# A change to a kernel

A Trainium2 kernel in Tile for eight cores. Each change is traced through the code before it is run; then its result is given, and at the end why.

## The inputs

From the reference program:

~~~python
D_MODEL = 2048
BATCH = 1
SEQ = 256
DEPTH = 2
SB_HEADS = 8
SB_HEAD_DIM = 128
SB_WIDTH = SB_HEADS * SB_HEAD_DIM
SB_BLOCK = 128
RW_HEAD_DIM = 64
RW_WIDTH = D_MODEL - SB_WIDTH
RW_HEADS = RW_WIDTH // RW_HEAD_DIM
RW_DECAY_LORA = 64
RW_AAA_LORA = 64
RW_GATE_LORA = 160
RW_LORA = RW_DECAY_LORA + RW_AAA_LORA + RW_GATE_LORA
RW_SHIFTED = 3 * RW_WIDTH + RW_LORA
EVEN_IN = 3 * SB_WIDTH + RW_SHIFTED
RW_GN_EPS = 64e-5
GLA_HEADS = 4
GLA_KEY = D_MODEL // 2
GLA_VAL = D_MODEL
GLA_DK = GLA_KEY // GLA_HEADS
GLA_DV = GLA_VAL // GLA_HEADS
GLA_GATE_RANK = 16
GLA_TAU = 16.0
GLA_CHUNK = 64
ODD_IN = 2 * GLA_KEY + 2 * GLA_VAL + GLA_GATE_RANK
D_FF = 5632
CONV_W = 3
N_EVEN = (DEPTH + 1) // 2
N_ODD = DEPTH // 2
DN_ALPHA = (2 * DEPTH) ** 0.25
DN_BETA = (8 * DEPTH) ** -0.25
LN_EPS = 1e-5
kernel_name = "hybrid_stickbreak_rwkv7_gla_convffn_deepnorm"
~~~

The reference program's inputs, by name, type and shape, before any split over the cores:

~~~text
x: bfloat16 [1, 256, 2048]
even_w_in: bfloat16 [1, 2048, 6432]
even_shift_mu: bfloat16 [1, 3360]
rw_w0: bfloat16 [1, 1024]
rw_w2: bfloat16 [1, 64, 1024]
rw_a0: bfloat16 [1, 1024]
rw_a2: bfloat16 [1, 64, 1024]
rw_g2: bfloat16 [1, 160, 1024]
rw_k_k: bfloat16 [1, 1024]
rw_k_a: bfloat16 [1, 1024]
rw_r_k: bfloat16 [1, 16, 64]
rw_gn_g: bfloat16 [1, 1024]
rw_gn_b: bfloat16 [1, 1024]
even_w_out: bfloat16 [1, 2048, 2048]
odd_w_in: bfloat16 [1, 2048, 6160]
gla_gate_w2: bfloat16 [1, 16, 1024]
gla_gate_b: bfloat16 [1, 1024]
gla_r_b: bfloat16 [1, 2048]
gla_gn_g: bfloat16 [1, 2048]
gla_gn_b: bfloat16 [1, 2048]
odd_w_out: bfloat16 [1, 2048, 2048]
ln_mix_g: bfloat16 [2, 2048]
ln_mix_b: bfloat16 [2, 2048]
ln_ffn_g: bfloat16 [2, 2048]
ln_ffn_b: bfloat16 [2, 2048]
ffn_w_up: bfloat16 [2, 2048, 11264]
ffn_conv_w: bfloat16 [2, 3, 5632]
ffn_conv_b: bfloat16 [2, 5632]
ffn_w_down: bfloat16 [2, 5632, 2048]
~~~

## The kernel

This version passes the check below. Parts that the changes do not touch are left out, as marked.

~~~python
import math
import ml_dtypes
import numpy as np
import concourse.bass as bass
from concourse import mybir
AF = mybir.ActivationFunctionType
ALU = mybir.AluOpType
BF = mybir.dt.bfloat16
F32 = mybir.dt.float32
T = 128
D = 2048
GROUPS = [list(range(8))]
# ... lines 13 to 17 left out
    row = (None, CORES)
# ... lines 19 to 27 left out
def _constants():
    i = np.arange(128)[:, None]
    t = np.arange(128)[None, :]
    ident = (i == t).astype(np.float32)
    strict = (i < t).astype(np.float32)
    incl = (i <= t).astype(np.float32)
    mask4 = np.concatenate([strict, incl, strict, incl], 1)
# ... lines 35 to 38 left out
    tri = (i >= t).astype(np.float32)
    ones = np.ones((128, 128), np.float32)
    neg = np.concatenate([np.zeros((128, 128), np.float32), np.where(i < t, 0.0, -1e30)], 1)
    bd = (i // 64 == t // 64).astype(np.float32)
# ... lines 43 to 47 left out
def kernel(tc, ins, outs):
    nc = tc.nc
    V, A, P = nc.vector, nc.scalar, nc.gpsimd
# ... lines 51 to 53 left out
    from contextlib import ExitStack
    with ExitStack() as es:
        wp = es.enter_context(tc.sbuf_pool(name="weights", bufs=1))
# ... lines 57 to 65 stand in the diff
        def load(dst, src):
            ins_ = nc.sync.dma_start(out=dst, in_=src)
            if len(paced) >= 3:
                tc.add_manual_dep(ins_.ins, paced[-3].ins.name,
                                  mybir.DependencyInfo(mybir.DependencyClass.Sync, mybir.DependencyReason.DATA),
                                  reason="pace weight loads")
            paced.append(ins_)
            return ins_
        A.preload_act_table_set(LNEXP)
        c1, c2 = _constants()
        c1d, c2d = nc.inline_tensor(c1, name="cst_a"), nc.inline_tensor(c2, name="cst_b")
# ... lines 77 to 81 left out
        ident = sp.tile([128, 128], BF, name="ident")
        cst = sp.tile([128, c2.shape[1]], BF, name="cst")
        sel = sp.tile([8, 128], F32, name="sel")
# ... lines 85 to 102 left out
        at = [0, 0]
        def rowload(key, n, src, width=128, q=None, late=True):
# ... lines 105 to 112 left out
        for key in ("rw_w0", "rw_a0", "rw_k_k", "rw_k_a", "rw_gn_g", "rw_gn_b"):
# ... lines 114 to 116 left out
        for key in ("gla_r_b", "gla_gn_g", "gla_gn_b"):
# ... lines 118 to 125 left out
        gtok = {}
        for i, key in enumerate(("ln_mix_g", "ln_ffn_g", "ln_mix_b", "ln_ffn_b")):
            nc.gpsimd.dma_start(out=lnrows[i * 32:i * 32 + 32, :], in_=ins[key][:, :].rearrange("l (a p) -> (l a) p", p=128))
            gtok[key] = sp.tile([128, 2, 256], BF, name=f"tok_{key}")
# ... lines 130 to 133 left out
        def kload(dst, src):
            src = src.rearrange("(a p) n -> p a n", p=128)
            a = dst.shape[1]
            step = max(1, min(a, 1536 // dst.shape[2]))
            for i in range(0, a, step):
                e = min(a, i + step)
                load(dst[:, i:e], src[:, i:e])
        w_l = wp.tile([128, 16, 288], BF, name="w_l", tag="ga")
        w_g = [wp.tile([128, 2, 16, 128], BF, name=f"w_g{i}", tag=f"g{i}") for i in range(3)]
        w_rkv = [w_g[0][:, 0], w_g[0][:, 1], w_g[1][:, 0]]
# ... lines 144 to 150 stand in the diff
        V.memset(w2p[:], 0.0)
        V.memset(a2p[:], 0.0)
# ... lines 153 to 155 left out
        nc.gpsimd.dma_start(out=g2p[:, 0, :], in_=ins["rw_g2"][0, 0:128, :])
        nc.gpsimd.dma_start(out=g2p[0:32, 1, :], in_=ins["rw_g2"][0, 128:160, :])
# ... lines 158 to 163 stand in the diff
        w_out = []
        up = []
        mixw = []
        def mix_columns(layer):
            for q in range(4):
                V.tensor_copy(mixw[layer][:, q * 4:q * 4 + 4, :].rearrange("p k (g c) -> p k g c", g=2),
                              up[layer][q][:].rearrange("p k (g c) -> p k g c", g=2)[:, :, :, 640:704])
        down = []
        def load_out(name, layer):
            w = wp.tile([128, 2, D], BF, name=f"w_out{layer}", tag="out")
            for a in range(2):
                src = ins[name][0, a * 128:a * 128 + 128, :] if layer else ins[name][0, bass.ds(pid * 128 + a * 1024, 128), :]
# ... lines 176 to 188 left out
            dn = wp.tile([128, 6, D], BF, name=f"down{layer}", tag="down")
# ... lines 190 to 202 left out
        o_q = wp.tile([128, 16, 256], BF, name="o_q", tag="ga")
# ... lines 204 to 213 left out
        for key, n in (("mask4", 512), ("lv", 896), ("tri", 128), ("ones", 128), ("neg", 256), ("bd", 128), ("bd64", 128), ("cen", 128), ("grp", 128)):
# ... lines 215 to 218 left out
        reset = sp.tile([128, 256], F32, name="reset")
# ... lines 220 to 222 left out
        eps = sp.tile([128, 3], F32, name="eps")
# ... lines 224 to 228 left out
        def transpose_x(j):
            for half in range(2):
                pt = mx(BF)
                for k in range(8):
                    nc.tensor.transpose(pt[:, k * 128:k * 128 + 128], xtok[j][:, (half * 8 + k) * 128:(half * 8 + k) * 128 + 128], ident[:])
                for e in range(2):
                    dst = xT[j][:, half * 8 + e * 4:half * 8 + e * 4 + 4, :]
                    src = pt[:, e * 512:e * 512 + 512].rearrange("p (k t) -> p k t", k=4)
# ... lines 237 to 244 left out
        def load_params(late):
            n = (NR1, NR2)[late]
            pt = mx(BF)
            nc.tensor.transpose(pt[:, 0:n], (rows1, rows2)[late][:], ident[0:n, 0:n])
            V.tensor_copy(prms[late][:], pt[:, 0:n])
            if late:
                pl = mx(BF)
                nc.tensor.transpose(pl[:, 0:128], lnrows[:], ident[:])
                V.tensor_scalar(lnp[:, 0:64], pl[:, 0:64], math.sqrt(2.0), None, op0=ALU.mult)
                V.tensor_copy(lnp[:, 64:128], pl[:, 64:128])
                for t in gtok.values():
                    P.tensor_copy(t[32:64], t[0:32])
                    P.tensor_copy(t[64:128], t[0:64])
        load_params(0)
        transpose_x(1)
        def pc(key, i=0):
            late, a0 = col[key]
            return prms[late][:, a0 + i:a0 + i + 1]
        identf = sp.tile([128, 128], F32, name="identf")
        V.tensor_copy(identf[:], ident[:])
        grp = sp.tile([128, 128], F32, name="grp")
        V.tensor_copy(grp[:], c["grp"])
        onem = sp.tile([128, 6], F32, name="onem")
# ... lines 268 to 275 stand in the diff
        def allgather(j, dst, src, pattern):
            with tc.collective(replica_groups=GROUPS, shared_outs=[dst], sems=1, stream=f"s{j}") as cc:
# ... lines 278 to 288 stand in the diff
        ubt = st([128, 6, 2 + 2 * T], BF, "ub", tag="gb")
# ... lines 290 to 294 left out
        vtp = [st([128, 2, 128], BF, f"vtp{j}") for j in range(2)]
# ... lines 296 to 303 left out
        oloc = [st([128, 2, T], BF, f"oloc{j}") for j in range(2)]
# ... lines 305 to 310 stand in the diff
            V.scalar_tensor_tensor(dst, ub[i][0:npart, t0:t0 + T], prm[0:npart, i:i + 1], um[0:npart], op0=ALU.mult, op1=ALU.add)
        def even_rw_in(j):
            R = RW[j]
            xs = lambda k: xT[j][:, k, :]
            lx = st([128, 3, T], F32, f"lx{j}")
            for i, (a, b) in enumerate(((0, 128), (128, 256), (256, 288))):
                p = acc()
# ... lines 318 to 323 stand in the diff
            V.tensor_scalar(ci[0:32, 2, :], lx[0:32, 2, :], -1.0, 40.0, op0=ALU.mult, op1=ALU.min)
            th = st([128, T], BF, f"th{j}")
            V.tensor_copy(th[64:128, :], lx[64:128, 0, :])
            A.activation(ci[:], ci[:], AF.Exp)
            A.activation(ci[:], ci[:], AF.Ln, bias=1.0)
            A.activation(ci[0:64, 0, :], ci[0:64, 0, :], AF.Exp, scale=-1.0)
            sgb = st([128, 2, T], BF, f"sgb{j}")
# ... lines 331 to 340 stand in the diff
            mm(pw[:, 2 * T:3 * T], g2p[:, 0, :], sgb[:, 0, :], True, False)
            mm(pw[:, 2 * T:3 * T], g2p[:, 1, :], sgb[:, 1, :], False, True)
            sw = st([128, 2, T], F32, f"sw{j}")
            V.tensor_scalar(sw[:, 0, :], pw[:, 0:T], pc("rw_w0"), -40.0, op0=ALU.add, op1=ALU.max)
            V.tensor_scalar(sw[:, 1, :], pw[:, T:2 * T], pc("rw_a0"), -40.0, op0=ALU.add, op1=ALU.max)
# ... lines 346 to 350 left out
            S = st([128, 1 + T], F32, f"cs{j}")
            V.memset(S[:, 0:1], 0.0)
            V.tensor_tensor_scan(S[:, 1:], onef[:], sw[:, 0, :], 0.0, op0=ALU.mult, op1=ALU.add)
            bias = st([128, 2], F32, f"bias{j}")
            V.tensor_scalar(bias[:, 0:1], S[:, 64:65], LAM, None, op0=ALU.mult)
            V.tensor_scalar(bias[:, 1:2], S[:, 64:65], -LAM, None, op0=ALU.mult)
            EP = st([128, 1 + T], F32, f"ep{j}")
# ... lines 358 to 417 stand in the diff
            ct = lambda l: st([128, 2, T], BF, "ct", bufs=2)
            def level_mask(l):
                C = ct(l)
                V.tensor_tensor(C[:], LT, lv[:, l:l + 1, :].to_broadcast([128, 2, T]), op=ALU.mult)
                return C
            TT = st([128, 2, T], BF, "tt", bufs=3)
            Tn = st([128, 2, T], BF, "tn", bufs=2)
# ... lines 425 to 435 stand in the diff
                if l < 6:
# ... lines 437 to 442 stand in the diff
                    Tn2 = st([128, 2, T], BF, "tn", bufs=2)
                    p2 = mx()
                    for h in range(2):
                        mm(p2[:, h * T:h * T + T], TT[:, h, :], X[:, h, :], True, False)
                        mm(p2[:, h * T:h * T + T], TT[:, h, :], ident[:], False, True)
                for h in range(2):
                    mm(p1[:, h * T:h * T + T], X[:, h, :], TT[:, h, :])
                if l < 6:
                    A.copy(Tn2[:], p2[:, 0:256].rearrange("p (h t) -> p h t", h=2))
                    Tn = Tn2
                V.tensor_tensor(TT2[:], p1[:, 0:256].rearrange("p (h t) -> p h t", h=2), TT[:], op=ALU.add)
# ... lines 454 to 462 stand in the diff
            for h in range(2):
# ... lines 464 to 475 stand in the diff
                    mm(pst[:, 0:128], R["kbt"][:, 1, :], utp[j][:, h, :], False, h == 1)
                R["pst"] = st([128, 128], F32, "pstate")
                V.tensor_scalar(R["pst"][:], pst[:, 0:128], R["EP"][:, T:T + 1], None, op0=ALU.mult)
            py = mx()
            if j == 1:
                mm(py[:, 0:T], stBD[:], AR[:, 1, :], True, False)
            for h in range(2):
                mm(py[:, 0:T], vtp[j][:, h, :], PM[:, h, 3, :], j == 0 and h == 0, False)
# ... lines 484 to 493 stand in the diff
            lnexp(rs[:], pv[:, 0:T], -0.5, eps[:, 1:2])
            yn = st([128, T], F32, f"yn{j}")
            V.tensor_tensor(yn[:], pcn[:, 0:T], rs[:], op=ALU.mult)
            V.scalar_tensor_tensor(yn[:], yn[:], pc("rw_gn_g"), R["bonus"][:], op0=ALU.mult, op1=ALU.add)
            V.scalar_tensor_tensor(oloc[j][:, 1, :], yn[:], pc("rw_gn_b"), R["g"][:], op0=ALU.add, op1=ALU.mult)
        def rw_state():
            for h in range(2):
                q = slice(64 * h, 64 * h + 64)
# ... lines 502 to 517 stand in the diff
            for s in range(j + 1):
                mm(pz[:, s * T:s * T + T], sbk[:, s * T:s * T + T], qT[:])
            z = st([128, 2 * T], F32, f"sz{j}", tag=f"lx{j}")
            V.scalar_tensor_tensor(z[:, 0:W], pz[:, 0:W], 128 ** -0.5, neg, op0=ALU.mult, op1=ALU.add)
            l = st([128, 2 * T], F32, f"sl{j}", tag=f"cin{j}")
# ... lines 523 to 530 stand in the diff
                mm(pf[:, 0:T], c["ones"], s_[:, T:2 * T], False, True)
                mm(pf[:, T:2 * T], c["tri"], s_[:, T:2 * T])
            else:
                mm(pf[:, 0:T], c["tri"], s_[:, 0:T])
# ... lines 535 to 544 stand in the diff
                (recv,) = cc.sems
                inc = cc.remote_dma_broadcast_einops(dst[:], src, remote_sem=recv, op=ALU.add, sizes=dict(t=16, g=8),
# ... lines 547 to 564 stand in the diff
            s1 = st([1, 256], F32, f"s1{j}", tag=f"var{j}")
            V.tensor_copy(s1[:], p[0:1, 0:256])
            s8 = st([8, 256], F32, f"s8{j}")
            allgather(j, s8[:], s1[:], "R p f -> S (R p) f")
            return s8
        I32 = mybir.dt.int32
        def normalize(j, z, s8, weights):
            pm = mx()
            mm(pm[:, 0:1], s8[:, 0:T], weights[:, 0:1])
            mm(pm[:, 1:2], s8[:, T:2 * T], weights[:, 0:1])
            w = st([128, 8], F32, f"nw{j}")
            V.tensor_copy(w[:, 0:2], pm[:, 0:2])
            V.scalar_tensor_tensor(w[:, 2:3], w[:, 0:1], w[:, 0:1], w[:, 1:2], op0=ALU.mult, op1=ALU.subtract)
# ... lines 578 to 586 stand in the diff
            zc = st([128, 2, T], F32, f"zc{j}", tag=f"zb{j}")
            V.tensor_tensor(zc[:], z[:], pb[:, 0:T].unsqueeze(1).to_broadcast([128, 2, T]), op=ALU.subtract)
            V.tensor_tensor(zc[:], zc[:], pb[:, T:2 * T].unsqueeze(1).to_broadcast([128, 2, T]), op=ALU.mult)
            return zc
        def layernorm(j, part, which, layer, last=False):
            z = st([128, 256], F32, f"tz{j}", tag=f"lnz{j}")
            sm = st([128, 2], F32, f"tsm{j}")
# ... lines 594 to 599 stand in the diff
            w = st([128, 8], F32, f"tw{j}")
            nv, y, t, rs, nm = (w[:, i:i + 1] for i in range(5))
            V.tensor_scalar(nv, mean, mean, pm[:, 1:2], op0=ALU.mult, op1=ALU.subtract)
            V.tensor_scalar(nv, nv, 0.0, -1e-5, op0=ALU.min, op1=ALU.add)
            V.tensor_scalar(y.bitcast(I32), nv.bitcast(I32), -0.5, float(0x5F3759DF - 0x40000000 - 0x400000), op0=ALU.mult, op1=ALU.add)
            for _ in range(2):
                V.scalar_tensor_tensor(t, y, y, nv, op0=ALU.mult, op1=ALU.mult)
                V.tensor_scalar(y, t, 1.5, y, op0=ALU.add, op1=ALU.mult)
# ... lines 608 to 622 stand in the diff
            V.tensor_tensor(hg[:].rearrange("p t (g n) -> p t g n", n=2), pt[:, 0:256].rearrange("p (n t g) -> p t g n", n=2, g=8),
                            gain.rearrange("p t (g n) -> p t g n", n=2), op=ALU.mult)
            hb = st([128, 16, 16], BF, f"hb{j}")
            V.tensor_tensor(hb[:], hg[:], shift, op=ALU.add)
            g = gather(j, hb[:].rearrange("p t a -> p (t a)"))
# ... lines 628 to 635 left out
        def gather(j, src):
            dst = st([128, 8, 256], BF, f"big{j}", bufs=1)
            allgather(j, dst[:], src, "R p f -> S p R f")
            return dst
        def tokens(g):
# ... lines 641 to 656 stand in the diff
                    proj(p[:, 0:T], lambda k: up[layer][k // 4][:, k % 4, i * 128:i * 128 + 128], hs)
                    proj(p[:, T:2 * T], lambda k: up[layer][k // 4][:, k % 4, 704 + i * 128:704 + i * 128 + 128], hs)
                    cw = [pc(("cw", layer, w), i) for w in range(3)]
                    cb = pc(("cb", layer), i)
                else:
                    proj(p[:, 0:T], lambda k: mixw[layer][:, k, :], hs)
                    cw = [pc("cwr", layer * 3 + w) for w in range(3)]
                    cb = pc("cbr", layer)
                q = slice(0, m)
                u = p[q, T:2 * T]
                if i == 5:
                    ux = st([64, T], F32, f"ux{j}", bufs=2, tag=f"um{j}")
                    A.copy(ux[:], p[64:128, 0:T])
                    u = ux[:]
                A.copy(gb[q, i, 2 + t0:2 + t0 + T], p[q, 0:T])
                ct = st([128, T], F32, f"cv{j}", bufs=2, tag=f"um{j}")
                A.activation(ct[q], p[q, 0:T], AF.Identity, scale=cw[2][q], bias=cb[q])
                V.scalar_tensor_tensor(ct[q], gb[q, i, 1 + t0:1 + t0 + T], cw[1][q], ct[q], op0=ALU.mult, op1=ALU.add)
# ... lines 675 to 681 stand in the diff
        gst = sp.tile([128, 2, 256], BF, name="gst")
        def gla(j, g):
            hs = tokens(g)
            pd = acc()
# ... lines 686 to 691 stand in the diff
                mm(pg[:, n * T:n * T + T], gw2[:, n * 128:n * 128 + 128], dg[:])
            for n in range(2):
                V.tensor_scalar(la[:, n, :], pg[:, n * T:n * T + T], pc("gate_b", n), None, op0=ALU.add)
# ... lines 695 to 700 left out
            b = st([128, 2, T], F32, f"gb_{j}", tag=f"sw{j}")
            V.tensor_tensor_scan(b[:].rearrange("p n t -> p (n t)"), reset[:], la[:].rearrange("p n t -> p (n t)"), 0.0, op0=ALU.mult, op1=ALU.add)
            ep = st([128, 2, T], F32, f"gep{j}", tag=f"pm{j}")
# ... lines 704 to 713 stand in the diff
            ki = st([128, 2, T], BF, f"ki{j}", tag=f"rw_r{j}")
            kx = st([128, 2, T], BF, f"gkx{j}", tag=f"nkk{j}")
            v3 = lambda p: p[:, 0:256].rearrange("p (n t) -> p n t", n=2)
            V.scalar_tensor_tensor(qd[:], v3(pq), 256 ** -0.5, ep[:], op0=ALU.mult, op1=ALU.mult)
            V.tensor_tensor(ki[:], v3(pk), en[:], op=ALU.mult)
# ... lines 719 to 728 stand in the diff
            pa2 = mx()
            for n in range(2):
                mm(pa2[:, 0:64], kx[:, n, :], qd[:, n, 64:128], n == 0, n == 1)
            incl = c["mask4"][:, 128:256]
            V.tensor_tensor(attT[j][0:64, 0:64], pa[0:64, 0:64], incl[0:64, 0:64], op=ALU.mult)
            V.tensor_tensor(attT[j][:, 64:128], pa2[:, 0:64], incl[:, 64:128], op=ALU.mult)
# ... lines 735 to 753 stand in the diff
                if j == 1:
                    for m in range(2):
# ... lines 756 to 762 stand in the diff
            rb = st([128, 2, T], F32, f"rb{j}", tag=f"cin{j}")
            sg = st([128, 2, T], F32, f"sg{j}", tag=f"lx{j}")
            for n in range(2):
                V.tensor_scalar(rb[:, n, :], pr[:, n * T:n * T + T], pc("gla_r_b", n), None, op0=ALU.add)
            V.tensor_scalar(sg[:], rb[:], -1.0, 40.0, op0=ALU.mult, op1=ALU.min)
            A.preload_act_table_set(LNEXP)
            A.activation(sg[:], sg[:], AF.Exp)
# ... lines 770 to 819 stand in the diff
~~~

## The check

Each version is built for the chip and then run in the instruction-level simulator with its race detector on. The run must end, and the outputs must be finite and agree with the reference within bounds. A version can fail by a data race, a semaphore race, a deadlock, NaN or inf, wrong values, a read of memory that it has not written, or a refusal by the build. The simulator fills memory that was never written with NaN and refuses most reads of bytes that still belong to an earlier tile. Tile gives a tile its slot at its first write; tiles of one tag take their slots in the order in which the code first writes them, while other ready work may be reordered; a deadlock over slots is found when the kernel is built.

## Change 1, to the kernel above

~~~diff
--- before.py
+++ after.py
@@ -57,9 +57,9 @@
         sp = es.enter_context(tc.sbuf_pool(name="acts", bufs=1))
         ps = es.enter_context(tc.psum_pool(name="psum", bufs=1))
         def acc():
-            return ps.tile([128, 512], F32, name="acc", tag="acc", bufs=3)
+            return ps.tile([128, 512], F32, name="acc", tag="acc", bufs=4)
         def mx(dt=F32):
-            return ps.tile([128, 512 if dt == F32 else 1024], dt, name="mx" if dt == F32 else "mxb", tag="mx", bufs=5)
+            return ps.tile([128, 512 if dt == F32 else 1024], dt, name="mx" if dt == F32 else "mxb", tag="mx", bufs=4)
         def st(shape, dt=F32, name="t", bufs=1, tag=None):
             return sp.tile(shape, dt, name=name, tag=tag or name, bufs=bufs)
         paced = []
@@ -144,7 +144,6 @@
         w_qkv = [w_g[1][:, 1], w_g[2][:, 0], w_g[2][:, 1]]
         for hh in range(2):
             kload(w_l[:, hh * 8:hh * 8 + 8], wi[0, hh * 1024:hh * 1024 + 1024, 6144:6432])
-        load(cst[:], c2d[:, :])
         w2p = sp.tile([128, 128], BF, name="w2p")
         a2p = sp.tile([128, 128], BF, name="a2p")
         g2p = sp.tile([128, 2, 128], BF, name="g2p")
@@ -158,6 +157,8 @@
         for i in (1, 0, 2):
             for hh in range(2):
                 kload(w_rkv[i][:, hh * 8:hh * 8 + 8], wi[0, hh * 1024:hh * 1024 + 1024, bass.ds(pid * 128 + (3072 + i * 1024), 128)])
+            if i == 1:
+                load(cst[:], c2d[:, :])
         for i in range(3):
             for hh in range(2):
                 kload(w_qkv[i][:, hh * 8:hh * 8 + 8], wi[0, hh * 1024:hh * 1024 + 1024, bass.ds(pid * 128 + i * 1024, 128)])
@@ -268,8 +269,14 @@
         V.tensor_scalar(onem[:], prm[:, 0:6], -1.0, 1.0, op0=ALU.mult, op1=ALU.add)
         onek = sp.tile([128, 1], F32, name="onek")
         V.tensor_scalar(onek[:], pc("rw_k_a"), -1.0, 1.0, op0=ALU.mult, op1=ALU.add)
+        spent = [0.0]
+        done = set()
         def mm(o, lhsT, rhs, start=True, stop=True):
+            spent[0] += math.prod(rhs.shape[1:]) * (0.5e-3 if rhs.dtype == BF else 2e-3)
             nc.tensor.matmul(o, lhsT, rhs, start=start, stop=stop)
+        def flip(o, in_):
+            spent[0] += 0.066
+            nc.tensor.transpose(o, in_, ident[:])
         def proj(o, w, rhs, n=16):
             for k in range(n):
                 mm(o, w(k), rhs(k), k == 0, k == n - 1)
@@ -278,11 +285,6 @@
                 (recv,) = cc.sems
                 inc = cc.remote_dma_broadcast_einops(dst, src, remote_sem=recv, repeat=pattern)
                 cc.wait_inc(recv, inc, acquire=[dst])
-        def reducescatter(j, dst, src):
-            with tc.collective(replica_groups=GROUPS, shared_outs=[dst], shared_ins=[src], sems=1, stream=f"s{j}") as cc:
-                (recv,) = cc.sems
-                inc = cc.remote_dma_broadcast_einops(dst, src, remote_sem=recv, reduce="R p S f -> S p f", op=ALU.add)
-                cc.wait_inc(recv, inc, acquire=[dst], acquire_for_writing=[src])
         def lnexp(dst, src, scale, bias, pre=1.0):
             A.activation(dst, src, AF.Ln, bias=bias, scale=pre)
             A.activation(dst, dst, AF.Exp, scale=scale)
@@ -305,6 +307,7 @@
         RW = [{} for _ in range(2)]
         def shifted(j, i, ps_ap, dst, npart=128):
             t0 = j * T
+            done.add(f"sh{i}{j}")
             A.copy(ub[i][0:npart, 1 + t0:1 + t0 + T], ps_ap)
             um = st([128, T], F32, f"um{j}", bufs=2)
             A.activation(um[0:npart], ps_ap, AF.Identity, scale=onem[0:npart, i:i + 1])
@@ -318,6 +321,7 @@
                 n = b - a
                 proj(p[0:n, 0:T], lambda k: w_l[:, k, a:b], xs)
                 shifted(j, 3 + i, p[0:n, 0:T], lx[0:n, i, :], n)
+                yield 0.0
             ci = cin[j]
             V.tensor_scalar(ci[0:64, 0, :], lx[0:64, 0, :], -2.0, 40.0, op0=ALU.mult, op1=ALU.min)
             V.tensor_scalar(ci[:, 1, :], lx[:, 1, :], -1.0, 40.0, op0=ALU.mult, op1=ALU.min)
@@ -331,10 +335,80 @@
             A.activation(sgb[:], ci[:, 1:3, :], AF.Exp, scale=-1.0)
             V.tensor_scalar(th[0:64, :], ci[0:64, 0, :], 2.0, -1.0, op0=ALU.mult, op1=ALU.add)
             for key, i in (("k", 1), ("r", 0), ("v", 2)):
+                yield ("at", {"k": 15.8, "r": 20.5, "v": 23.5}[key])
+                if j:
+                    yield ("wait", f"sh{i}0")
                 p = acc()
                 proj(p[:, 0:T], lambda k: w_rkv[i][:, k, :], xs)
                 R[key] = st([128, T], BF if key == "v" else F32, f"rw_{key}{j}")
                 shifted(j, i, p[:, 0:T], R[key][:])
+                if key != "k":
+                    continue
+                kx = st([128, T], F32, f"kx{j}", tag=f"yn{j}")
+                V.tensor_scalar(kx[:], R["k"][:], pc("rw_k_k"), None, op0=ALU.mult)
+                sq = st([128, T], BF, f"sq{j}")
+                A.activation(sq[:], R["k"][:], AF.Square, scale=pc("rw_k_k"))
+                yield 1.1
+                pn = mx()
+                mm(pn[:, 0:T], c["bd"], sq[:])
+                rs = st([128, T], F32, f"rs{j}")
+                V.tensor_scalar(rs[:], pn[:, 0:T], 1e-24, None, op0=ALU.max)
+                A.activation(rs[:], rs[:], AF.Ln, scale=1e6)
+                A.activation(rs[:], rs[:], AF.Exp, scale=-0.5, bias=eps[:, 2:3])
+                nkk = st([128, T], F32, f"nkk{j}")
+                V.scalar_tensor_tensor(nkk[:], kx[:], -1.0, rs[:], op0=ALU.mult, op1=ALU.mult)
+                yield from decay(j, th, sgb)
+                sw = R["sw"]
+                k2 = st([128, T], F32, f"k2{j}")
+                V.tensor_scalar(k2[:], sw[:, 1, :], pc("rw_k_a"), onek[:], op0=ALU.mult, op1=ALU.add)
+                V.tensor_tensor(k2[:], k2[:], R["k"][:], op=ALU.mult)
+                b = st([128, T], F32, f"rwb{j}")
+                V.scalar_tensor_tensor(b[:], nkk[:], -1.0, sw[:, 1, :], op0=ALU.mult, op1=ALU.mult)
+                EP, EN = R["EP"], R["EN"]
+                AR = st([128, 2, T], BF, f"ar{j}")
+                V.tensor_tensor(AR[:, 0, :], nkk[:], EP[:, 0:T], op=ALU.mult)
+                Bt = st([128, T], BF, f"bt{j}")
+                Kt = st([128, T], BF, f"kt{j}")
+                V.tensor_tensor(Bt[:], b[:], EN[:], op=ALU.mult)
+                V.tensor_tensor(Kt[:], k2[:], EN[:], op=ALU.mult)
+                PM = st([128, 2, 4, T], BF, f"pm{j}")
+                R.update(AR=AR, Bt=Bt, Kt=Kt, PM=PM)
+                yield 2.6
+                p2 = mx()
+                for h in range(2):
+                    q = slice(64 * h, 64 * h + 64)
+                    mm(p2[:, h * 256:h * 256 + 128], Bt[q, :], AR[q, 0, :])
+                    mm(p2[:, h * 256 + 128:h * 256 + 256], Kt[q, :], AR[q, 0, :])
+                V.tensor_tensor(PM[:, :, 0:3:2, :], p2[:].rearrange("p (h a t) -> p h a t", h=2, a=2),
+                                c["mask4"][:, 0:128].unsqueeze(1).unsqueeze(1).to_broadcast([128, 2, 2, T]), op=ALU.mult)
+                done.add(f"tri{j}")
+            V.tensor_tensor(AR[:, 1, :], R["r"][:], EP[:, 1:], op=ALU.mult)
+            rk = st([128, T], BF, f"rk{j}")
+            V.scalar_tensor_tensor(rk[:], R["r"][:], pc("rw_r_k"), k2[:], op0=ALU.mult, op1=ALU.mult)
+            yield 1.2
+            p2 = mx()
+            for h in range(2):
+                q = slice(64 * h, 64 * h + 64)
+                mm(p2[:, h * 256:h * 256 + 128], Bt[q, :], AR[q, 1, :])
+                mm(p2[:, h * 256 + 128:h * 256 + 256], Kt[q, :], AR[q, 1, :])
+            V.tensor_tensor(PM[:, :, 1:4:2, :], p2[:].rearrange("p (h a t) -> p h a t", h=2, a=2),
+                            c["mask4"][:, 128:256].unsqueeze(1).unsqueeze(1).to_broadcast([128, 2, 2, T]), op=ALU.mult)
+            pb = mx()
+            mm(pb[:, 0:T], c["bd"], rk[:])
+            R["bonus"] = st([128, T], BF, f"bon{j}")
+            V.tensor_tensor(R["bonus"][:], pb[:, 0:T], R["v"][:], op=ALU.mult)
+            pt = mx(BF)
+            flip(pt[:, 0:128], R["v"][:])
+            if j == 0:
+                flip(pt[:, 128:256], Kt[:])
+                flip(pt[:, 256:384], Bt[:])
+                R["kbt"] = st([128, 2, 128], BF, "kbt")
+                A.copy(R["kbt"][:], pt[:, 128:384].rearrange("p (a k) -> p a k", a=2))
+            for h in range(2):
+                A.copy(vtp[j][:, h, 64 * h:64 * h + 64], pt[:, 64 * h:64 * h + 64])
+            done.add(f"rwin{j}")
+        def decay(j, th, sgb):
+            R = RW[j]
             pw = mx()
             mm(pw[:, 0:T], w2p[:], th[:])
             mm(pw[:, T:2 * T], a2p[:], th[:])
@@ -358,60 +432,13 @@
             A.activation(EP[:], S[:], AF.Exp, scale=-LAM, bias=bias[:, 0:1])
             EN = st([128, T], F32, f"en{j}", tag=f"grs{j}")
             A.activation(EN[:], S[:, 1:], AF.Exp, scale=LAM, bias=bias[:, 1:2])
-            R["EP"] = EP
+            R.update(EP=EP, EN=EN, sw=sw)
             if j == 1:
                 R["em"] = st([128, 1], F32, "em")
                 A.activation(R["em"][:], S[:, 64:65], AF.Exp, scale=-LAM)
-            kx = st([128, T], F32, f"kx{j}", tag=f"yn{j}")
-            V.tensor_scalar(kx[:], R["k"][:], pc("rw_k_k"), None, op0=ALU.mult)
-            sq = st([128, T], BF, f"sq{j}")
-            A.activation(sq[:], R["k"][:], AF.Square, scale=pc("rw_k_k"))
-            pn = mx()
-            mm(pn[:, 0:T], c["bd"], sq[:])
-            rs = st([128, T], F32, f"rs{j}")
-            V.tensor_scalar(rs[:], pn[:, 0:T], 1e-24, None, op0=ALU.max)
-            A.activation(rs[:], rs[:], AF.Ln, scale=1e6)
-            A.activation(rs[:], rs[:], AF.Exp, scale=-0.5, bias=eps[:, 2:3])
-            nkk = st([128, T], F32, f"nkk{j}")
-            V.scalar_tensor_tensor(nkk[:], kx[:], -1.0, rs[:], op0=ALU.mult, op1=ALU.mult)
-            k2 = st([128, T], F32, f"k2{j}")
-            V.tensor_scalar(k2[:], sw[:, 1, :], pc("rw_k_a"), onek[:], op0=ALU.mult, op1=ALU.add)
-            V.tensor_tensor(k2[:], k2[:], R["k"][:], op=ALU.mult)
-            b = st([128, T], F32, f"rwb{j}")
-            V.scalar_tensor_tensor(b[:], nkk[:], -1.0, sw[:, 1, :], op0=ALU.mult, op1=ALU.mult)
-            AR = st([128, 2, T], BF, f"ar{j}")
-            V.tensor_tensor(AR[:, 0, :], nkk[:], EP[:, 0:T], op=ALU.mult)
-            V.tensor_tensor(AR[:, 1, :], R["r"][:], EP[:, 1:], op=ALU.mult)
-            Bt = st([128, T], BF, f"bt{j}")
-            Kt = st([128, T], BF, f"kt{j}")
-            V.tensor_tensor(Bt[:], b[:], EN[:], op=ALU.mult)
-            V.tensor_tensor(Kt[:], k2[:], EN[:], op=ALU.mult)
-            rk = st([128, T], BF, f"rk{j}")
-            V.scalar_tensor_tensor(rk[:], R["r"][:], pc("rw_r_k"), k2[:], op0=ALU.mult, op1=ALU.mult)
-            pb = mx()
-            mm(pb[:, 0:T], c["bd"], rk[:])
-            R["bonus"] = st([128, T], BF, f"bon{j}")
-            V.tensor_tensor(R["bonus"][:], pb[:, 0:T], R["v"][:], op=ALU.mult)
-            R.update(AR=AR, Bt=Bt, Kt=Kt)
-            PM = st([128, 2, 4, T], BF, f"pm{j}")
-            for h in range(2):
-                q = slice(64 * h, 64 * h + 64)
-                p4 = mx()
-                ar = AR[q].rearrange("p a t -> p (a t)")
-                mm(p4[:, 0:256], Bt[q, :], ar)
-                mm(p4[:, 256:512], Kt[q, :], ar)
-                V.tensor_tensor(PM[:, h].rearrange("p a t -> p (a t)"), p4[:], c["mask4"], op=ALU.mult)
-            R["PM"] = PM
-            pt = mx(BF)
-            nc.tensor.transpose(pt[:, 0:128], R["v"][:], ident[:])
-            if j == 0:
-                nc.tensor.transpose(pt[:, 128:256], Kt[:], ident[:])
-                nc.tensor.transpose(pt[:, 256:384], Bt[:], ident[:])
-                R["kbt"] = st([128, 2, 128], BF, "kbt")
-                A.copy(R["kbt"][:], pt[:, 128:384].rearrange("p (a k) -> p a k", a=2))
-            for h in range(2):
-                A.copy(vtp[j][:, h, 64 * h:64 * h + 64], pt[:, 64 * h:64 * h + 64])
+            yield 0.0
         def rw_inverse(j):
+            yield ("wait", f"tri{j}")
             R = RW[j]
             LT = R["PM"][:, :, 0, :]
             lv = c["lv"].rearrange("p (l t) -> p l t", l=7)
@@ -425,11 +452,13 @@
             C0 = level_mask(0)
             V.tensor_tensor(TT[:], C0[:], ident[:].unsqueeze(1).to_broadcast([128, 2, T]), op=ALU.add)
             CT = level_mask(1)
+            yield 1.2
             pt = mx(BF)
             for h in range(2):
-                nc.tensor.transpose(pt[:, h * 128:h * 128 + 128], TT[:, h, :], ident[:])
+                flip(pt[:, h * 128:h * 128 + 128], TT[:, h, :])
             A.copy(Tn[:], pt[:, 0:256].rearrange("p (h t) -> p h t", h=2))
             for l in range(1, 7):
+                yield 0.55
                 px = mx()
                 for h in range(2):
                     mm(px[:, h * T:h * T + T], CT[:, h, :], Tn[:, h, :])
@@ -437,6 +466,7 @@
                     CTn = level_mask(l + 1)
                 X = st([128, 2, T], BF, "xx", bufs=2)
                 V.tensor_copy(X[:], px[:, 0:256].rearrange("p (h t) -> p h t", h=2))
+                yield 0.55
                 p1 = mx()
                 TT2 = st([128, 2, T], BF, "tt", bufs=3)
                 if l < 6:
@@ -454,9 +484,15 @@
                 TT = TT2
                 CT = CTn
             R["TT"] = TT
+            done.add(f"inv{j}")
         def rw_out(j):
+            yield ("wait", f"rwin{j}")
             R = RW[j]
             PM, AR = R["PM"], R["AR"]
+            if j == 1:
+                yield ("wait", "out0")
+                rw_state()
+            yield 0.6
             pz = mx()
             if j == 1:
                 mm(pz[:, 0:128], AR[:, 0, :], stBD[:], True, False)
@@ -464,12 +500,16 @@
                 mm(pz[:, 64 * h:64 * h + 64], PM[:, h, 2, :], vtp[j][:, h, 64 * h:64 * h + 64], j == 0, j == 0 or h == 1)
             Z = st([128, 128], BF, f"z{j}")
             V.tensor_copy(Z[:], pz[:, 0:128])
+            yield ("wait", f"inv{j}")
+            yield 0.55
             pu = mx()
             for h in range(2):
                 mm(pu[:, 64 * h:64 * h + 64], R["TT"][:, h, :], Z[:, 64 * h:64 * h + 64])
             V.tensor_copy(utp[j][:, 0, 0:64], pu[:, 0:64])
             A.copy(utp[j][:, 1, 64:128], pu[:, 64:128])
+            yield 0.55
             if j == 0:
+                done.add("out0")
                 pst = mx()
                 for h in range(2):
                     mm(pst[:, 0:128], R["kbt"][:, 0, :], vtp[j][:, h, :], h == 0, False)
@@ -484,10 +524,12 @@
                 mm(py[:, 0:T], utp[j][:, h, :], PM[:, h, 1, :], False, h == 1)
             y = st([128, T], BF, f"y{j}")
             A.copy(y[:], py[:, 0:T])
+            yield 0.5
             pcn = mx()
             mm(pcn[:, 0:T], c["cen"], y[:])
             ysq = st([128, T], BF, f"ysq{j}")
             A.activation(ysq[:], pcn[:, 0:T], AF.Square)
+            yield 0.5
             pv = mx()
             mm(pv[:, 0:T], c["bd64"], ysq[:])
             rs = st([128, T], F32, f"grs{j}")
@@ -502,16 +544,22 @@
                 V.tensor_scalar(stBD[q, q], RW[0]["pst"][q, q], RW[1]["em"][q, :], None, op0=ALU.mult)
         def sb_block(j):
             xs = lambda k: xT[j][:, k, :]
+            yield ("at", 26.3)
             pq = acc()
             proj(pq[:, 0:T], lambda k: w_qkv[0][:, k, :], xs)
             qT = st([128, T], BF, f"sbq{j}")
             A.copy(qT[:], pq[:, 0:T])
+            yield ("at", 29.3)
             pk = acc()
             proj(pk[:, 0:T], lambda k: w_qkv[1][:, k, :], xs)
             V.tensor_copy(sbk[:, j * T:(j + 1) * T], pk[:, 0:T])
+            yield ("at", 32.3)
+            if j == 1:
+                yield ("wait", "sbkv0")
             pv = acc()
             proj(pv[:, 0:T], xs, lambda k: w_qkv[2][:, k, :])
             V.tensor_copy(sbv[:, j, :], pv[:, 0:T])
+            done.add(f"sbkv{j}")
             W = (j + 1) * T
             neg = c["neg"][:, 256 - W:]
             pz = mx()
@@ -523,8 +571,10 @@
             A.activation(l[:, 0:W], z[:, 0:W], AF.Abs)
             A.activation(l[:, 0:W], l[:, 0:W], AF.Exp, scale=-1.0)
             A.activation(l[:, 0:W], l[:, 0:W], AF.Ln, bias=1.0)
+            yield 0.3
             s_ = st([128, 2 * T], BF, f"ss{j}")
             V.scalar_tensor_tensor(s_[:, 0:W], z[:, 0:W], 0.0, l[:, 0:W], op0=ALU.max, op1=ALU.add)
+            yield 1.6
             pf = mx()
             if j == 1:
                 mm(pf[:, 0:T], c["tri"], s_[:, 0:T], True, False)
@@ -535,10 +585,12 @@
             V.tensor_tensor(z[:, 0:W], z[:, 0:W], pf[:, 0:W], op=ALU.subtract)
             w = st([128, 2 * T], BF, f"sw_{j}")
             A.activation(w[:, 0:W], z[:, 0:W], AF.Exp)
+            yield 1.1
             po = mx()
             for s in range(j + 1):
                 mm(po[:, 0:T], sbv[:, s, :], w[:, s * T:s * T + T], s == 0, s == j)
             A.copy(oloc[j][:, 0, :], po[:, 0:T])
+            done.add(f"sb{j}")
         def scatter_sum(j, src):
             dst = st([128, 256], BF, f"rsd{j}", tag=f"sgb{j}")
             with tc.collective(replica_groups=GROUPS, shared_outs=[dst[:]], shared_ins=[src], sems=1, stream=f"s{j}") as cc:
@@ -547,18 +599,26 @@
                                                      reduce="R (S t) (g f) -> S (t g) f")
                 cc.wait_inc(recv, inc, acquire=[dst[:]], acquire_for_writing=[src])
             return dst
-        def token_proj(j, lhs, rhs, n):
+        def token_proj(j, lhs, rhs, n, last_lat=0.0):
             src = st([128, D], BF, f"rsrc{j}", tag=f"xT{j}")
-            for s in range(4):
-                p = acc()
+            for h in range(2):
+                pair = [acc(), acc()]
                 for k in range(n):
-                    mm(p[:], lhs(k), rhs(k)[:, s * 512:s * 512 + 512], k == 0, k == n - 1)
-                (A.copy if s % 2 else V.tensor_copy)(src[:, s * 512:s * 512 + 512], p[:])
+                    if k == n - 1 and h == 0:
+                        yield last_lat
+                    for e in range(2):
+                        s = 2 * h + e
+                        mm(pair[e][:], lhs(k), rhs(k)[:, s * 512:s * 512 + 512], k == 0, k == n - 1)
+                for e in range(2):
+                    s = 2 * h + e
+                    (A.copy if e else V.tensor_copy)(src[:, s * 512:s * 512 + 512], pair[e][:])
+                yield 0.0
             return scatter_sum(j, src[:])
         def stats(j, z, key):
             zb = st([128, 2, 2, T], BF, f"zb{j}")
             V.tensor_copy(zb[:, :, 0, :], z[:])
             A.activation(zb[:, :, 1, :], z[:], AF.Square)
+            yield 1.0
             p = mx()
             for n in range(2):
                 mm(p[0:1, 0:256], c["ones"][:, 0:1], zb[:, n].rearrange("p a t -> p (a t)"), n == 0, n == 1)
@@ -578,9 +638,10 @@
             V.tensor_scalar(w[:, 2:3], w[:, 2:3], 0.0, -1e-5, op0=ALU.min, op1=ALU.add)
             V.tensor_scalar(w[:, 3:4].bitcast(I32), w[:, 2:3].bitcast(I32), -0.5, float(0x5F3759DF - 0x40000000), op0=ALU.mult, op1=ALU.add)
             V.tensor_scalar(w[:, 4:5], w[:, 2:3], 0.5, None, op0=ALU.mult)
-            for _ in range(3):
+            for _ in range(2):
                 V.scalar_tensor_tensor(w[:, 5:6], w[:, 3:4], w[:, 3:4], w[:, 4:5], op0=ALU.mult, op1=ALU.mult)
                 V.tensor_scalar(w[:, 3:4], w[:, 5:6], 1.5, w[:, 3:4], op0=ALU.add, op1=ALU.mult)
+            yield 2.6
             pb = mx()
             mm(pb[:, 0:T], w[:, 0:1].to_broadcast([128, 128]), identf[:])
             mm(pb[:, T:2 * T], w[:, 3:4].to_broadcast([128, 128]), identf[:])
@@ -594,6 +655,7 @@
             V.scalar_tensor_tensor(z[:], hf[j][:], ALPHA, part[:], op0=ALU.mult, op1=ALU.add, accum_out=sm[:, 0:1])
             zq = st([128, 256], F32, f"tq{j}", tag=f"zb{j}")
             A.activation(zq[:], z[:], AF.Square, accum_out=sm[:, 1:2])
+            yield 1.1
             pm = mx()
             mm(pm[:, 0:2], grp[:], sm[:])
             mean = pm[:, 0:1]
@@ -608,15 +670,16 @@
             if last:
                 zn = st([128, 256], F32, f"tq{j}", tag=f"zb{j}")
                 V.tensor_scalar(zn[:], z[:], mean, y, op0=ALU.subtract, op1=ALU.mult)
-                V.tensor_tensor(zn[:], zn[:], lastg[:], op=ALU.mult)
+                V.tensor_tensor(zn[:], zn[:], lastg[0][:], op=ALU.mult)
                 ft = st([128, 256], BF, f"ft{j}", tag=f"zn{j}")
                 V.tensor_tensor(ft[:], zn[:], gtok[f"ln_{which}_b"][:, layer, :], op=ALU.add)
                 return gather(j, ft[:])
             zn = st([128, 256], BF, f"zn{j}")
             V.tensor_scalar(zn[:], z[:], mean, y, op0=ALU.subtract, op1=ALU.mult)
+            yield 2.7
             pt = mx(BF)
             for n in range(2):
-                nc.tensor.transpose(pt[:, n * 128:n * 128 + 128], zn[:, n * 128:n * 128 + 128], ident[:])
+                flip(pt[:, n * 128:n * 128 + 128], zn[:, n * 128:n * 128 + 128])
             at = (0 if which == "mix" else 32) + layer * 16
             gain, shift = (lnp[:, o:o + 16].unsqueeze(1).to_broadcast([128, 16, 16]) for o in (at, at + 64))
             hg = st([128, 16, 16], F32, f"hg{j}", tag=f"zb{j}")
@@ -641,16 +704,23 @@
             v = g[:].rearrange("p r (t a) -> p a (r t)", a=16)
             return lambda k: v[:, k]
         def out_proj(j, layer):
-            return token_proj(j, lambda a: oloc[j][:, a, :], lambda a: w_out[layer][:, a, :], 2)
-        gbs = [st([128, 6, 2 + 2 * T], BF, "gb")]
-        V.memset(gbs[0][:, :, 0:2], 0.0)
+            return (yield from token_proj(j, lambda a: oloc[j][:, a, :], lambda a: w_out[layer][:, a, :], 2))
+        gbs = []
         def ffn(j, layer, g):
             hs = tokens(g)
+            if not gbs:
+                gbs.append(st([128, 6, 2 + 2 * T], BF, "gb"))
+                V.memset(gbs[0][:, :, 0:2], 0.0)
             gb = gbs[0]
             t0 = j * T
             hid = st([128, 6, T], BF, f"hid{j}", tag=f"pm{j}")
             P.memset(hid[64:128, 5, :], 0.0)
-            for i in range(6):
+            if j == 0:
+                mix_columns(layer)
+            else:
+                yield ("wait", f"conv{layer}0")
+            for i in (0, 5, 1, 2, 3, 4):
+                yield 0.0
                 p = acc()
                 m = 128 if i < 5 else 64
                 if i < 5:
@@ -675,7 +745,9 @@
                 V.scalar_tensor_tensor(ct[q], gb[q, i, t0:t0 + T], cw[0][q], ct[q], op0=ALU.mult, op1=ALU.add)
                 A.activation(ct[q], ct[q], AF.Gelu)
                 V.tensor_tensor(hid[q, i, :], ct[q], u, op=ALU.mult)
-            return token_proj(j, lambda k: hid[:, k, :], lambda k: down[layer][:, k, :], 6)
+            done.add(f"conv{layer}{j}")
+            order = (5, 0, 1, 2, 3, 4)
+            return (yield from token_proj(j, lambda k: hid[:, order[k], :], lambda k: down[layer][:, order[k], :], 6, 0.3))
         attT = [st([128, T], BF, f"attT{j}") for j in range(2)]
         for j in range(2):
             P.memset(attT[j][:], 0.0)
@@ -686,6 +758,7 @@
             proj(pd[0:16, 0:T], lambda k: o_dg[:, k, :], hs)
             dg = st([16, T], BF, f"dg{j}")
             V.tensor_copy(dg[:], pd[0:16, 0:T])
+            yield 0.5
             pg = mx()
             la = st([128, 2, T], F32, f"la{j}", tag=f"lx{j}")
             for n in range(2):
@@ -704,10 +777,11 @@
             en = st([128, 2, T], F32, f"gen{j}", tag=f"zb{j}")
             A.activation(ep[:], b[:], AF.Exp, scale=1.0 / 16)
             A.activation(en[:], b[:], AF.Exp, scale=-1.0 / 16)
+            yield 0.0
             pq = acc()
+            for n in range(2):
+                proj(pq[:, n * T:n * T + T], lambda k: o_q[:, k, n * 128:n * 128 + 128], hs)
             pk = acc()
-            for n in range(2):
-                proj(pq[:, n * T:n * T + T], lambda k: o_q[:, k, n * 128:n * 128 + 128], hs)
             for n in range(2):
                 proj(pk[:, n * T:n * T + T], lambda k: o_k[:, k, n * 128:n * 128 + 128], hs)
             qd = st([128, 2, T], BF, f"qd{j}", tag=f"rw_k{j}")
@@ -719,10 +793,12 @@
             for n in range(2):
                 V.tensor_scalar(kx[:, n, 0:64], ki[:, n, 0:64], ep[:, n, 63:64], None, op0=ALU.mult)
             V.tensor_copy(kx[:, :, 64:128], ki[:, :, 64:128])
+            yield 0.0
             pv = acc()
             proj(pv[:, 0:256], hs, lambda k: o_v[:, k, :])
             vt = st([128, 256], BF, f"gvt{j}", tag=f"rwb{j}")
             A.copy(vt[:], pv[:, 0:256])
+            yield 0.4
             pa = mx()
             for n in range(2):
                 mm(pa[0:64, 0:64], ki[:, n, 0:64], qd[:, n, 0:64], n == 0, n == 1)
@@ -735,19 +811,17 @@
             if j == 0:
                 pt = mx(BF)
                 for n in range(2):
-                    nc.tensor.transpose(pt[:, n * 128:n * 128 + 128], kx[:, n, :], ident[:])
+                    flip(pt[:, n * 128:n * 128 + 128], kx[:, n, :])
                 kxt = st([128, 256], BF, "kxt", tag="kbt")
                 A.copy(kxt[:], pt[:, 0:256])
-                pS = mx()
-                for n in range(2):
-                    mm(pS[:, n * 256:n * 256 + 256], kxt[:, n * 128:n * 128 + 128], vt[:])
-                for n in range(2):
-                    V.tensor_scalar(gst[:, n, :], pS[:, n * 256:n * 256 + 256], ep[:, n, 127:128], None, op0=ALU.mult)
             else:
                 qs = st([128, 2, T], BF, "qs", tag="rw_g1")
                 V.tensor_copy(qs[:, :, 0:64], qd[:, :, 0:64])
                 for n in range(2):
                     V.tensor_scalar(qs[:, n, 64:128], qd[:, n, 64:128], ep[:, n, 63:64], None, op0=ALU.mult)
+            if j == 1:
+                yield ("wait", "gst")
+            yield 0.6
             po = mx()
             for n in range(2):
                 mm(po[:, n * T:n * T + T], vt[:, n * 128:n * 128 + 128], attT[j][:], True, j == 0)
@@ -756,7 +830,15 @@
                         mm(po[:, n * T:n * T + T], gst[:, m, n * 128:n * 128 + 128], qs[:, m, :], False, m == 1)
             o = st([128, 2, T], F32, f"lnz{j}")
             V.tensor_copy(o[:], v3(po))
-            s8 = stats(j, o, "gla")
+            if j == 0:
+                pS = mx()
+                for n in range(2):
+                    mm(pS[:, n * 256:n * 256 + 256], kxt[:, n * 128:n * 128 + 128], vt[:])
+                for n in range(2):
+                    V.tensor_scalar(gst[:, n, :], pS[:, n * 256:n * 256 + 256], ep[:, n, 127:128], None, op0=ALU.mult)
+                done.add("gst")
+            s8 = yield from stats(j, o, "gla")
+            yield 0.0
             pr = acc()
             for n in range(2):
                 proj(pr[:, n * T:n * T + T], lambda k: o_r[:, k, n * 128:n * 128 + 128], hs)
@@ -770,50 +852,75 @@
             A.activation(sg[:], sg[:], AF.Ln, bias=1.0)
             A.activation(sg[:], sg[:], AF.Exp, scale=-1.0)
             V.tensor_tensor(rb[:], rb[:], sg[:], op=ALU.mult)
-            zc = normalize(j, o, s8, sel[:])
+            yield 1.6
+            zc = yield from normalize(j, o, s8, sel[:])
             for n in range(2):
                 V.tensor_scalar(zc[:, n, :], zc[:, n, :], pc("gla_gn_g", n), pc("gla_gn_b", n), op0=ALU.mult, op1=ALU.add)
             V.tensor_tensor(oloc[j][:], zc[:], rb[:], op=ALU.mult)
+            done.add(f"gla{j}")
         def final(j, g):
             nc.sync.dma_start(out=out[0, j * T:(j + 1) * T, :].rearrange("(r t) (g f) -> (t g) r f", t=16, g=8), in_=g[:])
-        zz, hb = [None, None], [None, None]
-        def oproj(j, layer):
-            zz[j] = out_proj(j, layer)
-        def ln(j, which, layer, last=False):
-            hb[j] = layernorm(j, zz[j], which, layer, last)
-        def feed(j, layer):
-            zz[j] = ffn(j, layer, hb[j])
-        even_rw_in(0)
-        rw_inverse(0)
-        sb_block(0)
-        rw_out(0)
-        oproj(0, 0)
-        even_rw_in(1)
-        load_params(1)
-        ln(0, "mix", 0)
-        rw_inverse(1)
-        sb_block(1)
-        rw_state()
-        rw_out(1)
-        oproj(1, 0)
-        mix_columns(0)
-        ln(1, "mix", 0)
-        feed(0, 0)
-        ln(0, "ffn", 0)
-        feed(1, 0)
-        gla(0, hb[0])
-        ln(1, "ffn", 0)
-        oproj(0, 1)
-        ln(0, "mix", 1)
-        gla(1, hb[1])
-        lastg = st([128, 256], F32, "lastg", tag="reset")
-        V.tensor_scalar(lastg[:], gtok["ln_ffn_g"][:, 1, :], math.sqrt(2.0), None, op0=ALU.mult)
-        mix_columns(1)
-        oproj(1, 1)
-        ln(1, "mix", 1)
-        feed(0, 1)
-        ln(0, "ffn", 1, True)
-        final(0, hb[0])
-        feed(1, 1)
-        ln(1, "ffn", 1, True)
-        final(1, hb[1])
+        lastg = [None]
+        def main(j):
+            yield ("at", 9.5 if j == 0 else 12.0)
+            yield from even_rw_in(j)
+            yield from rw_out(j)
+            if j == 0:
+                load_params(1)
+            yield ("wait", f"sb{j}")
+            yield 1.8
+            z = yield from out_proj(j, 0)
+            yield 6.0
+            g = yield from layernorm(j, z, "mix", 0)
+            yield 3.8
+            yield "fill"
+            z = yield from ffn(j, 0, g)
+            yield "chain"
+            yield 6.0
+            g = yield from layernorm(j, z, "ffn", 0)
+            yield 3.8
+            yield from gla(j, g)
+            yield 1.5
+            z = yield from out_proj(j, 1)
+            yield 6.0
+            g = yield from layernorm(j, z, "mix", 1)
+            yield 3.8
+            yield "fill"
+            if j == 0:
+                yield ("wait", "gla1")
+                lastg[0] = st([128, 256], F32, "lastg", tag="reset")
+                V.tensor_scalar(lastg[0][:], gtok["ln_ffn_g"][:, 1, :], math.sqrt(2.0), None, op0=ALU.mult)
+            z = yield from ffn(j, 1, g)
+            yield "chain"
+            yield 6.0
+            g = yield from layernorm(j, z, "ffn", 1, True)
+            final(j, g)
+        def run(streams):
+            clock = 0.0
+            live = [dict(gen=g, rank=r, fill=0, ready=0.0, wait=None, i=i) for i, (r, g) in enumerate(streams)]
+            while live:
+                free = [q for q in live if q["wait"] is None or q["wait"] in done]
+                now = [q for q in free if q["ready"] <= clock]
+                pick = min(now, key=lambda q: q["rank"] + q["fill"]) if now else min(free, key=lambda q: q["ready"])
+                clock = max(clock, pick["ready"])
+                pick["wait"] = None
+                spent[0] = 0.0
+                try:
+                    what = next(pick["gen"])
+                except StopIteration:
+                    live.remove(pick)
+                    clock += spent[0]
+                    continue
+                clock += spent[0]
+                pick["ready"] = clock
+                if isinstance(what, float):
+                    pick["ready"] = clock + what
+                elif isinstance(what, str):
+                    pick["fill"] = 10 if what == "fill" else 0
+                elif what[0] == "at":
+                    pick["ready"] = max(clock, what[1])
+                else:
+                    pick["wait"] = what[1]
+        ET = mybir.EngineType
+        with tc.manual_schedule(engines={ET.PE, ET.DVE, ET.Activation}):
+            run([(0, main(0)), (0.5, rw_inverse(0)), (1, sb_block(0)), (2, main(1)), (2.5, rw_inverse(1)), (3, sb_block(1))])
~~~

### Trace

1. The diff, hunk by hunk.
- PSUM: tag `acc` goes from 3 to 4 slots, tag `mx` from 5 to 4.
- `load(cst[:], ...)` moves behind the `w_rkv[1]` loads.
- `mm` and the new `flip` add a cost to `spent`; `done` is a set of names.
- The uncalled `reducescatter` is removed.
- `even_rw_in` becomes a generator. The kk and decay work moves under key "k". The `PM` products, formerly one `p4` per head, become two `p2` tiles, each holding both heads.
- `rw_inverse`, `rw_out`, `sb_block`, `stats`, `normalize`, `layernorm`, `ffn`, `gla` and `token_proj` gain yields. `token_proj` holds a pair of `acc` tiles.
- `normalize` runs 2 Newton trips instead of 3.
- `gbs` and `lastg` are made late. The ffn order becomes 0,5,1,2,3,4.
- `run` interleaves six streams under `manual_schedule` for PE, DVE and Activation.

2. PSUM space. 4 + 4 tiles of 2 KiB make 8 banks, exactly the PSUM of a partition, the same total as 3 + 5.

3. `cst`. The load still stands before the printed `c[...]` readers (`grp`, `bd`, `mask4`), and `ident` is another tile. The number of paced loads is unchanged. Closed.

4. Can an `acc` tile held over a yield use up the slots? Only `token_proj` holds any: `yield last_lat` comes with both tiles of `pair` open, so 2 slots per main stream. With main(0) parked there, main(1) in `gla` opens `pq` and `pk`, making 4, and both are read before the next yield. With both mains parked, 4 are held, and a third user would be `sb_block`. However, `out_proj(1,0)` comes after `("wait", "sb1")`, so both `sb_block` streams are over by then. No cycle.

5. `mx` tiles over yields. `px` is copied to `X` before `yield 0.55`. `p2` and `p1` are read inside their segment. `normalize` copies `pm` into `w` before `yield 2.6`. None stays open, and four suffice.

6. Tags shared by `rw_inverse(0)` and `rw_inverse(1)`, which overlap in the clock (tri0 near 21, tri1 a little later, each chain's yields about 8 units).
- `ct`, 2 slots: each stream carries one mask over a yield. At l=1 the `px` matmuls read `CT` before `level_mask(2)` takes a slot, so the old one is released by instructions already issued. At l=6 no mask is made.
- `tt`, 3 slots: one carried per stream plus the transient `TT2`.
- `tn`, 2 slots: `Tn` is last read by `px`, before `Tn2` is written.
- `xx`, 2 slots: one per stream.
All four counts fit.

7. Order of the shift buffer. The lora part of j=1 reads `ub[i][.., 128:256]`, whose column 128 is written by j=0, and no `wait` stands there. main(0) starts at 9.5; its first two lora segments cost 16 × 128 × 0.5e-3 = 1.02 each, and each ends in `yield 0.0`. With rank 0 it is picked again at 10.5 and 11.5, so all three are issued before main(1), ready at 12.0 with rank 2, is picked. For k, r and v, `("wait", f"sh{i}0")` orders them.

8. Late tiles. `gbs` shares tag `gb` with `ubt`, so its memset has to be issued after the last `shifted` of j=1. That one comes shortly after 23.5. main(0) reaches `ffn` only after sb0 (past 32.3) plus 1.8, 6.0, 1.1, 2.7 and 3.8, so beyond 47. `lastg` takes tag `reset` after `("wait", "gla1")`, when both gate scans are issued. `rsrc{j}` takes `xT{j}` after `sb{j}` and the end of `even_rw_in(j)`. These orders hold.

9. New names. `AR`, `Bt`, `Kt`, `k2`, `EP` and `PM` are set in the "k" trip, which comes first; the "r" and "v" trips `continue`, so they remain bound afterwards. `sw`, `EP` and `EN` come from `R.update` in `decay`, which ends in a yield and so is a generator. `PM[:, :, 0:3:2]` and `PM[:, :, 1:4:2]` together cover slots 0 to 3. `LT` reads slot 0 after `tri{j}`, and `rw_out` reads slots 1 and 3 after `rwin{j}`.

10. The `p2` tile of the "k" trip. The lines are `p2 = mx()`, then for h in 0,1 with `q = slice(64 * h, 64 * h + 64)`: `mm(p2[:, h * 256:h * 256 + 128], Bt[q, :], AR[q, 0, :])` and the same with `Kt`. Run by hand:
- h=0: operands on partitions 0 to 63, K=64, row tile 0; output columns 0:128 and 128:256, partitions 0 to 127.
- h=1: operands on partitions 64 to 127, row tile 64; output columns 256:384 and 384:512 of the same tile.
The tile is 512 fp32, one 2 KiB bank. So row tiles 0 and 64 write one bank in all four quadrants, in matmuls issued back to back.

11. Does anything order the `Kt` matmul of h=0 before the `Bt` matmul of h=1? Both are on TensorE with only issue order between them; no other engine's instruction or wait lies between. The operands are all ready by then, and the output columns are disjoint, so no data dependency delays the second. The Trainium skill's page on TensorE states that matmuls in different row groups run concurrently, starting about 4 ns apart. They finish in program order, but that does not keep them from writing in the same period.

12. Is such an overlap allowed? The Trainium skill's page on PSUM says different row tiles may not access one bank at the same time and that software must separate them; measured, two such writes into one bank and quadrant raise `PSUM_COLLISION`, at 4 or more fp32 columns per matmul. Here there are 128 columns. Tile gives two TensorE instructions queue order only, which is not enough across row tiles. The old code had `p4 = mx()` inside the loop, so each head had its own bank. The change moves the tile out of the loop and loses that separation.

13. The second `p2`, for `AR[q, 1, :]`, repeats the fault, and both occur for j=0 and j=1. The `start=True` flags do no harm, since nothing accumulates in these columns. Other matmuls that share a tile (`pz`, `pu`, `px`, `p1`, `pg`) use one row tile each.

14. Two Newton trips in `normalize`: the error of the bit-trick start falls to about 5e-6, small beside the bf16 results. Not a value failure.

15. Weighing. The printed slot and order questions close, so the build is expected to finish. The first fault in execution is the `p2` bank written from row tiles 0 and 64 with nothing between; it is met at the first "k" trip, on every schedule that keeps the code order. The forecast is a PSUM bank conflict, reported as a data race. What remains open is whether the detector counts two TensorE writes, and the unseen lines.

Verdict before the run: it fails with a data race (chance of passing: 14 in 100).

### Result

The version failed with a data race.

~~~text
concourse.bass_interp.WorkerRaceCondition: Worker process crashed during simulation: 1 (exit code 1), 2 (exit code 1), 3 (exit code 1), 4 (exit code 1), 5 (exit code 1), 6 (exit code 1), 7 (exit code 1), 8 (exit code 1)
Worker 1 raised bass_rust.PsumBankConflict: PSUM bank conflict (core 0): PE WRITE(mx_680) and the earlier PE WRITE(mx_680) both use PSUM bank 3, partitions 0-31, and nothing orders them: the earlier instruction is PE instruction #346 and engine PE is only synchronized with PE instructions through #332. PSUM collision: two Tensor Engine matmuls from different row tiles (stationary operands at SBUF partitions 0 and 64, tiling mode 64x128) write the same PSUM bank quadrant (partitions 0-127 and 0-127) without ordering. The PE array runs different row tiles of one tiling mode concurrently; on trn2 [cut]
Prior Instruction I-682 :  PE Matmult out=[dt.float32@mx_680_set+128:[[512, 128], [1, 128]]] in=[dt.bfloat16@ar0_628_set:[[256, 64], [1, 128]], dt.bfloat16@kt0_631_set:[[128, 64], [1, 128]]] start_tensor_calc=True stop_tensor_calc=True tile_size=(64, 128) tile_position=(0, 0) ldweights=False  layer=timed_kernel
Current Instruction I-683 :  PE Matmult out=[dt.float32@mx_680_set+256:[[512, 128], [1, 128]]] in=[dt.bfloat16@ar0_628_set+16384:[[256, 64], [1, 128]], dt.bfloat16@bt0_630_set+8192:[[128, 64], [1, 128]]] start_tensor_calc=True stop_tensor_calc=True tile_size=(64, 128) tile_position=(64, 0) ldweights=False  layer=timed_kernel
Prior Instruction Traceback:
File "kernel.py", line 926, in kernel
run([(0, main(0)), (0.5, rw_inverse(0)), (1, sb_block(0)), (2, main(1)), (2.5, rw_inverse(1)), (3, sb_block(1))])
File "kernel.py", line 909, in run
what = next(pick["gen"])
File "kernel.py", line 866, in main
yield from even_rw_in(j)
~~~

## Trying a fix

Steps 10 to 13 found this fault. `mx_680` is the "k" trip's `p2`: I-682 is `Kt` of head 0 at row tile 0, I-683 is `Bt` of head 1 at row tile 64, both on PSUM bank 3 with nothing between. The second `p2` needs the same cure: one tile per head.

~~~diff
--- before.py
+++ after.py
@@ -375,11 +375,11 @@
                 R.update(AR=AR, Bt=Bt, Kt=Kt, PM=PM)
                 yield 2.6
-                p2 = mx()
                 for h in range(2):
                     q = slice(64 * h, 64 * h + 64)
-                    mm(p2[:, h * 256:h * 256 + 128], Bt[q, :], AR[q, 0, :])
-                    mm(p2[:, h * 256 + 128:h * 256 + 256], Kt[q, :], AR[q, 0, :])
-                V.tensor_tensor(PM[:, :, 0:3:2, :], p2[:].rearrange("p (h a t) -> p h a t", h=2, a=2),
-                                c["mask4"][:, 0:128].unsqueeze(1).unsqueeze(1).to_broadcast([128, 2, 2, T]), op=ALU.mult)
+                    p2 = mx()
+                    mm(p2[:, 0:128], Bt[q, :], AR[q, 0, :])
+                    mm(p2[:, 128:256], Kt[q, :], AR[q, 0, :])
+                    V.tensor_tensor(PM[:, h, 0:3:2, :], p2[:, 0:256].rearrange("p (a t) -> p a t", a=2),
+                                    c["mask4"][:, 0:128].unsqueeze(1).to_broadcast([128, 2, T]), op=ALU.mult)
                 done.add(f"tri{j}")
             V.tensor_tensor(AR[:, 1, :], R["r"][:], EP[:, 1:], op=ALU.mult)
@@ -387,11 +387,11 @@
             V.scalar_tensor_tensor(rk[:], R["r"][:], pc("rw_r_k"), k2[:], op0=ALU.mult, op1=ALU.mult)
             yield 1.2
-            p2 = mx()
             for h in range(2):
                 q = slice(64 * h, 64 * h + 64)
-                mm(p2[:, h * 256:h * 256 + 128], Bt[q, :], AR[q, 1, :])
-                mm(p2[:, h * 256 + 128:h * 256 + 256], Kt[q, :], AR[q, 1, :])
-            V.tensor_tensor(PM[:, :, 1:4:2, :], p2[:].rearrange("p (h a t) -> p h a t", h=2, a=2),
-                            c["mask4"][:, 128:256].unsqueeze(1).unsqueeze(1).to_broadcast([128, 2, 2, T]), op=ALU.mult)
+                p2 = mx()
+                mm(p2[:, 0:128], Bt[q, :], AR[q, 1, :])
+                mm(p2[:, 128:256], Kt[q, :], AR[q, 1, :])
+                V.tensor_tensor(PM[:, h, 1:4:2, :], p2[:, 0:256].rearrange("p (a t) -> p a t", a=2),
+                                c["mask4"][:, 128:256].unsqueeze(1).to_broadcast([128, 2, T]), op=ALU.mult)
             pb = mx()
             mm(pb[:, 0:T], c["bd"], rk[:])
~~~

Two live tiles never share a bank, and a reused slot waits for its mask product, so row tiles 0 and 64 no longer meet in one bank. Each `p2` is read inside its own trip. `pcn`, held over a yield, leaves at least two of the four `mx` slots even with both mains parked, enough for `p1` and `p2`. The masks and the slots of `PM` are unchanged. The remaining risk is a fault behind this one in the interleaved streams. Chance of passing: 77 in 100.

The patched version passed the check.

The pass confirms that a tile per head separates row tiles 0 and 64, and that four `mx` slots suffice; the patched version was not run on a chip. The patch cures the fault and keeps the split into "k" and later products. It gives up one mask product over both heads, so each `p2` site has two. No run tested the second site's hunk alone.

## Why change 1 failed

The Trainium skill's page on PSUM decides the case: different row tiles may not access one bank at the same time, and software must separate them, since disjoint columns and queue order do not. Before the change `p4 = mx()` stood inside the head loop and gave each head its own bank. A chip would be harmed too: the page measures error 1004 for such writes at 4 or more fp32 columns.

The trace in hindsight. The forecast before the change's run was right, and steps 10 to 12 decided it: the message confirms the very pair that step 11 asks about.

Step 5 is false in saying that no `mx` tile stays open over a yield: in `rw_out`, `pcn` is written before a `yield 0.5` and read after it by `yn`. That is one slot per main stream, so its conclusion that four slots suffice is not upset, and the patched version was built with four.

Step 15's doubt whether the detector counts two TensorE writes is settled: it does. The failing run ended at the "k" trip of j=0, so it never judged the second `p2` of step 13; the patched version separates it too. Step 14's 5e-6 is an estimate without shown working, but the value check passed with two Newton trips. The conclusions of steps 4 to 8 on slots and order fit the later pass.

To carry over. When one PSUM tile takes matmuls whose operands lie on different partition slices, as after it is moved out of their loop, check whether matmuls from different row tiles of one tiling mode write one bank and quadrant with no wait or explicit drain between them; TensorE queue order and disjoint columns do not separate them.
